# Two transformer blocks with latent, windowed and gated linear attention

A Trainium2 kernel in Tile, and a series of changes to it. Each change is traced through the code, then its result is given.

Each projection splits activations and weights into a float32r high part and a residual, and TensorE accumulates the products high·high, high·low and low·high in one PSUM bank. `w_parts` streams weight tiles by DMA into `wraw` and splits them into `whl`, and `stream`, `proj_a`, `proj_b`, `proj_m`, `proj_first` and `proj_last` consume the chunks. Attention heads, statistics and gates run as generators in `Side`, which `tick` advances between weight parts and `flush` drains before their results are read. ScalarE and VectorE evacuate the banks into the shared slots of `big` and `scr`. The framework derives the semaphore waits between conflicting accesses, and the order in which tiles of one tag take their slots, from the order in which the code writes and reads the tiles.

## The inputs

The reference program's inputs, by name, type and shape:

~~~text
x: float32 [1, 256, 2048]
positions: int32 [1, 256]
norm_attn_pre: float32 [1, 2048]
norm_attn_post: float32 [1, 2048]
w_in: float32 [1, 2048, 4160]
q_latent_norm: float32 [1, 512]
kv_latent_norm: float32 [1, 512]
w_uq: float32 [1, 512, 1536]
w_ukv: float32 [1, 512, 2048]
w_out: float32 [1, 2048, 2048]
norm_mlp_pre: float32 [1, 2048]
norm_mlp_post: float32 [1, 2048]
w_up: float32 [1, 2048, 8192]
w_down: float32 [1, 8192, 2048]
norm1_g_2: float32 [1, 2048]
w_in_2: float32 [1, 2048, 4640]
attn_q_norm_g_2: float32 [1, 128]
attn_k_norm_g_2: float32 [1, 128]
attn_sink_2: float32 [1, 8]
gla_wa2_fwd_2: float32 [1, 16, 512]
gla_ba_fwd_2: float32 [1, 512]
gla_wa2_bwd_2: float32 [1, 16, 512]
gla_ba_bwd_2: float32 [1, 512]
gla_out_norm_g_2: float32 [1, 256]
w_out_2: float32 [1, 2048, 2048]
norm2_g_2: float32 [1, 2048]
w_up_2: float32 [1, 2048, 11264]
conv_w_2: float32 [1, 3, 11264]
conv_b_2: float32 [1, 11264]
w_down_2: float32 [1, 5632, 2048]
~~~

## The kernel

This version passes the check below. Parts that the changes do not touch are left out, as marked.

~~~python
import math
from contextlib import ExitStack
import numpy as np
import concourse.bass as bass
import concourse.tile as tile
from concourse import mybir
from concourse._compat import with_exitstack
F32 = mybir.dt.float32
F32R = mybir.dt.float32r
BF16 = mybir.dt.bfloat16
I32 = mybir.dt.int32
AF = mybir.ActivationFunctionType
ALU = mybir.AluOpType
AX = mybir.AxisListType
PSUM = bass.MemoryType.PSUM
P = 128
T = 256
D = 2048
NC = 16
EPS = 1e-6
NEG = -1e30
G_PRE1, G_CQ, G_CKV, G_PRE2, G_PRE3, G_PRE4, G_BAF, G_BAB, G_CW, G_CB = (
    0, 16, 20, 24, 40, 56, 72, 76, 80, 80 + 264)
G_N = 80 + 352
A_DM, A_DC, A_CM, A_PERM, A_IROW, A_ICOL = 0, 384, 768, 1152, 1280, 1312
A_N = 1313
B_WM, B_COS, B_SIN = 0, 512, 768
B_N = 1024
def _constants():
    i = np.arange(P)[:, None]
    j = np.arange(P)[None, :]
    def causal(f):
        return np.concatenate([f(i, j), f(i + P, j), f(i + P, j + P)], axis=1)
    def count(t, s):
        d = t - s
        c = (d >= 0) & (d <= 128)
        c = c.astype(np.float32) + ((d >= 0) & (d % 4 == 0)) + ((d >= 0) & (d % 16 == 0))
        return c.astype(np.float32)
# ... lines 39 to 51 left out
    irow = np.tile(np.concatenate([inv16, inv16])[None, :], (P, 1))
# ... lines 53 to 65 left out
    cb = np.concatenate(wm + cos + sin, axis=1).astype(np.float32)
    same = (i // 64) == (j // 64)
    mf = (same & (i <= j)).astype(np.int32)
    mb = (same & (i > j)).astype(np.int32)
    cm = np.concatenate([mf, mb], axis=1).astype(np.int32)
    return np.eye(P, dtype=np.float32), ca, cb, cm
WIDTH, RATE1, RATE2 = 2, 2, 2
@with_exitstack
def tile_two_blocks(ctx: ExitStack, tc: tile.TileContext, a: dict, out: bass.AP):
    nc = tc.nc
    wraw = ctx.enter_context(tc.tile_pool(name="wraw", bufs=3))
    whl = ctx.enter_context(tc.tile_pool(name="whl", bufs=6))
    big = ctx.enter_context(tc.tile_pool(name="big", bufs=12))
    cst = ctx.enter_context(tc.tile_pool(name="cst", bufs=1))
    scr = ctx.enter_context(tc.tile_pool(name="scr", bufs=2))
    sml = ctx.enter_context(tc.tile_pool(name="sml", bufs=4))
    psb = ctx.enter_context(tc.tile_pool(name="psb", bufs=5, space=PSUM))
    drm = ctx.enter_context(tc.tile_pool(name="drm", bufs=1, space=bass.MemoryType.DRAM))
    pss = ctx.enter_context(tc.tile_pool(name="pss", bufs=3, space=PSUM))
    def slot(shape, dt, name):
        return big.tile(shape, dt, tag="s8", name=name)
    def scratch(shape, name, dt=F32):
        return scr.tile(shape, dt, tag="t2", name=name, bufs=10)
    def junk():
        return scr.tile([P, 512], BF16, tag="junk", name="junk", bufs=2)
    def col(n, name):
        return sml.tile([P, n], F32, tag="col", name=name, bufs=24)
    def bankb(name):
        return psb.tile([P, 512], F32, tag="b", name=name)
    def banks(name):
        return pss.tile([P, 512], F32, tag="s", name=name)
    def mm(ps, lhsT, rhs, start, stop):
        nc.tensor.matmul(ps, lhsT, rhs, start=start, stop=stop, skip_group_check=True)
    def flip(ps, src, start):
        nc.tensor.matmul(ps, src, ident, start=start, stop=True, is_transpose=True, skip_group_check=True)
    def bcast_rows(src, n):
        return bass.AP(tensor=src.tensor, offset=src.offset, ap=[[0, P], [1, n]])
    ident = cst.tile([P, P], F32, tag="ident", name="ident")
    gains = cst.tile([P, G_N], F32, tag="gains", name="gains")
    mhalf = cst.tile([P, 4], F32, tag="mhalf", name="mhalf")
    hpi = cst.tile([P, 1], F32, tag="hpi", name="hpi")
    one = cst.tile([P, 1], F32, tag="one", name="one")
    warm = junk()
    nc.vector.memset(warm, 0.0)
    ps = bankb("warm")
    for i in range(7):
        mm(ps, warm[:, :P], warm, True, True)
    nc.vector.memset(mhalf, -0.5)
    nc.vector.memset(one, 1.0)
    nc.vector.memset(hpi, math.pi / 2)
    nc.scalar.activation(junk()[:, :1], one, AF.Square)
    class Side:
        def __init__(self):
            self.todo, self.rate = [], 0
        def add(self, key, gen):
            self.todo.append((key, gen))
        def step(self):
            for i in range(min(WIDTH, len(self.todo))):
                try:
                    next(self.todo[i][1])
                except StopIteration:
                    del self.todo[i]
                    return
        def tick(self):
            for _ in range(self.rate):
                if self.todo:
                    self.step()
        def flush(self, keys=None):
            while any(keys is None or k in keys for k, _ in self.todo):
                self.step()
    side = Side()
    def split(hi, lo, src):
        nc.scalar.copy(hi, src)
        return nc.vector.tensor_sub(lo, src, hi.bitcast(F32))
    def rstd(ss, n, width):
        v = col(n, "v")
        nc.vector.tensor_scalar(v, ss, 1.0 / width, EPS, op0=ALU.mult, op1=ALU.add)
        r = col(n, "r")
        nc.gpsimd.tensor_tensor(r, v, mhalf[:, :n], op=ALU.pow)
        return r
    def token_sum(ps, parts, start, stop):
        n = len(parts)
        for tb in range(2):
            for i, q in enumerate(parts):
                mm(ps[:, tb:tb + 1], q[:, tb * P:(tb + 1) * P], one, start and tb == 0 and i == 0,
                   stop and i == n - 1)
    def new_T(n, name):
        tiles = [slot([P, 4, 2, T], F32R, f"{name}{j}") for j in range((n + 3) // 4)]
        return tiles
    def hl(tiles, c):
        t = tiles[c // 4]
        return t[:, c % 4, 0, :], t[:, c % 4, 1, :]
    def hl2(tiles, c):
        return tiles[c // 4][:, c % 4].rearrange("p a t -> p (a t)")
    def spread(r):
        ps = banks("spr")
        for tb in range(2):
            mm(ps[:, tb * P:(tb + 1) * P], r[:, tb:tb + 1].to_broadcast([P, P]), ident, tb == 0, True)
        return ps[:, :T]
    def gain(g):
        return gains[:, g:g + 1]
    def scaled_split(hi, lo, src, g):
        nc.scalar.activation(hi, src, AF.Copy, scale=g)
        return nc.vector.scalar_tensor_tensor(lo, src, g, hi.bitcast(F32), op0=ALU.mult, op1=ALU.subtract)
    def w_parts(nk, n, loads, pieces=1, first=False, fold=None):
        raw = wraw.tile([P, nk, n], F32, tag="raw", name="raw")
        q = nk // pieces
        for i in range(pieces):
            if first:
                fetch_xT(i, 1)
                if i == 0:
                    nc.scalar.dma_start(gains[:, :G_PRE2], a["gains"][:, :G_PRE2])
            for o, m, src in loads:
                nc.sync.dma_start(raw[:, i * q:(i + 1) * q, o:o + m],
                                  src[i * q * P:(i + 1) * q * P].rearrange("(k p) n -> p k n", p=P))
        h = nk // max(2, pieces)
        for i in range(nk // h):
            if first:
                split_xT(i)
            hi = whl.tile([P, h, n], F32R, tag="hi", name="whi")
            lo = whl.tile([P, h, n], F32R, tag="lo", name="wlo")
            r = raw[:, i * h:(i + 1) * h]
            if fold is None:
                split(hi, lo, r)
            else:
                for k in range(h):
                    scaled_split(hi[:, k], lo[:, k], r[:, k], gain(fold + i * h + k))
            yield [(i * h + k, hi[:, k], lo[:, k]) for k in range(h)]
            side.tick()
    def stream(xT, ks, loads_of, ktile=4, before=None, pieces=1, both=False, fold=None):
        nk = len(ks)
        for k0 in range(0, nk, ktile):
            kk = min(ktile, nk - k0)
            if before is not None:
                before(k0)
            for part in w_parts(kk, *loads_of(ks[k0], kk),
                                pieces=pieces if k0 == 0 else 2 if pieces > 1 and k0 == ktile else 1,
                                first=pieces > 1 and k0 == 0, fold=None if fold is None else fold + k0):
                yield [(k0 + k == 0, k0 + k == nk - 1, *hl(xT, ks[k0 + k]),
                        *([hl2(xT, ks[k0 + k])] if both else []), wh, wl) for k, wh, wl in part]
    def rows_mm(ps, tb, part, n=512):
        s = slice(tb * P, (tb + 1) * P)
        o = ps[tb][:, :n]
        for first, last, xh, xl, wh, wl in part:
            mm(o, xh[:, s], wh, first, False)
            mm(o, xh[:, s], wl, False, False)
            mm(o, xl[:, s], wh, False, last)
    def proj_b(xT, ks, loads_of, evac, n=512, before=None, fold=None):
        ps = [bankb(f"pb{tb}") for tb in range(2)]
        for part in stream(xT, ks, loads_of, before=before, fold=fold):
            for e in part:
                for tb in range(2):
                    rows_mm(ps, tb, [e], n)
        for tb in range(2):
            evac(tb, ps[tb])
    TRAIL = LEAD = 8
    def proj_last(xT, ks, loads_of, evac, done0=None, mid=None, before=None):
        ps = [bankb(f"pb{tb}") for tb in range(2)]
        held, k = [], 0
        for part in stream(xT, ks, loads_of, before=before):
            if k < len(ks) - TRAIL:
                for e in part:
                    for tb in range(2):
                        rows_mm(ps, tb, [e])
            else:
                rows_mm(ps, 0, part)
                held.append(part)
            k += len(part)
        evac(0, ps[0])
        if done0:
            done0()
        for i, part in enumerate(held):
            if i == len(held) - 1 and mid:
                mid()
            rows_mm(ps, 1, part)
        evac(1, ps[1])
    def proj_first(xT, ks, loads_of, flips, evac, n=512, fold=None):
        ps = [bankb(f"pb{tb}") for tb in range(2)]
        parts = stream(xT, ks, loads_of, fold=fold)
        got = [next(parts), next(parts)]
        flips(0, 1)
        rows_mm(ps, 0, got[0], n)
        got.append(next(parts))
        flips(0, 2)
        rows_mm(ps, 0, got[1], n)
        got.append(next(parts))
        flips(0, 3)
        rows_mm(ps, 0, got[2], n)
        flips(1, 0)
        rows_mm(ps, 0, got[3], n)
        flips(1, 1)
        rows_mm(ps, 1, got[0], n)
        rows_mm(ps, 1, got[1], n)
        flips(1, 2)
        rows_mm(ps, 1, got[2], n)
        flips(1, 3)
        rows_mm(ps, 1, got[3], n)
        for part in parts:
            for e in part:
                for tb in range(2):
                    rows_mm(ps, tb, [e], n)
        for tb in range(2):
            evac(tb, ps[tb])
    def flipper(hT, src_of, g0=None):
        def flips(tb, j):
            ps = banks("fl")
            src = src_of(tb, j)
            for i in range(4):
                flip(ps[:, i * P:(i + 1) * P], src[:, i * P:(i + 1) * P], i == 0)
            hi = hT[j][:, :, 0, tb * P:(tb + 1) * P]
            lo = hT[j][:, :, 1, tb * P:(tb + 1) * P]
            pv = ps.rearrange("p (c t) -> p c t", t=P)
            if g0 is None:
                split(hi, lo, pv)
            else:
                for i in range(4):
                    scaled_split(hi[:, i], lo[:, i], pv[:, i], gain(g0 + 4 * j + i))
        return flips
    def col4(j):
        return slice(j * 512, (j + 1) * 512)
    def mean_of(ss, n, pre, extra=None):
        t = col(1, "mt")
        nc.vector.reduce_sum(t, ss[:, :n], axis=AX.X)
        if extra is None:
            nc.vector.tensor_scalar(pre, t, 1.0 / D, EPS, op0=ALU.mult, op1=ALU.add)
        else:
            nc.vector.scalar_tensor_tensor(pre, t, 1.0 / D, extra, op0=ALU.mult, op1=ALU.add)
    def last_rstd(ss, pre):
        v = col(1, "lv")
        nc.vector.scalar_tensor_tensor(v, ss, 1.0 / D, pre, op0=ALU.mult, op1=ALU.add)
        r = col(1, "lr")
        nc.gpsimd.tensor_tensor(r, v, mhalf[:, :1], op=ALU.pow)
        return r
    def sum_squares(src, res):
        ss = col(2, "ssq")
        for tb in range(2):
            s4 = col(4, "ss4")
            for j in range(4):
                nc.scalar.activation(junk(), src[tb][:, col4(j)], AF.Square, accum_out=s4[:, j:j + 1])
                yield
            nc.vector.reduce_sum(ss[:, tb:tb + 1], s4, axis=AX.X)
            yield
        res.append(rstd(ss, 2, D))
    def proj_a(xT, ks, loads_of, evac, n=512, ktile=4, before=None, pieces=1):
        ps = [bankb(f"pa{b}") for b in range(n // 256)]
        def body(part):
            for m in range(n // P):
                o = ps[m // 2][:, (m % 2) * T:(m % 2) * T + T]
                c = slice(m * P, (m + 1) * P)
                for first, last, xh, xl, wh, wl in part:
                    mm(o, wh[:, c], xh, first and m % 2 == 0, False)
                    mm(o, wh[:, c], xl, False, False)
                    mm(o, wl[:, c], xh, False, last)
        for part in stream(xT, ks, loads_of, ktile, before, pieces):
            body(part)
        evac(ps)
    turn = [0]
    def proj_m(xT, ks, loads_of, evac, fold=None):
        turn[0] ^= 1
        ps = [banks(f"pm{b}") if turn[0] and b < 3 else bankb(f"pm{b}") for b in range(4)]
        for part in stream(xT, ks, loads_of, both=True, fold=fold):
            for m in range(4):
                for first, last, xh, xl, xb, wh, wl in part:
                    mm(ps[m], wh[:, m * P:(m + 1) * P], xb, first, last)
            for m in range(4):
                for first, last, xh, xl, xb, wh, wl in part:
                    mm(ps[m][:, T:], wl[:, m * P:(m + 1) * P], xh, False, last)
        for m in range(4):
            evac(m, ps[m][:, :T], ps[m][:, T:])
    def cols_of(w, c0, n=512):
        return lambda k, kk: (n, [(0, n, w[k * P:(k + kk) * P, c0:c0 + n])])
    def evac_hl(dst, c, ps):
        hi, lo = hl(dst, c)
        nc.scalar.copy(hi, ps)
        nc.vector.tensor_sub(lo, ps, hi.bitcast(F32))
    hT = new_T(NC, "hT")
    xT = [slot([P, 8, T], F32, f"xT{j}") for j in range(2)]
    def chunk(tiles, c, n=1):
        t = tiles[c // 8]
        return t[:, c % 8] if n == 1 else t[:, c % 8:c % 8 + n]
    def fetch_xT(k, n):
        (nc.sync if k else nc.scalar).dma_start(chunk(xT, k, n), a["xt"][k * P:(k + n) * P, :].rearrange("(k p) t -> p k t", p=P)
                          if n > 1 else a["xt"][k * P:(k + 1) * P, :])
    def split_xT(k):
        scaled_split(*hl(hT, k), chunk(xT, k), gain(G_PRE1 + k))
    def load_xT(k0):
        if k0 == 0:
            return
        for k in range(k0, k0 + 4, 2):
            fetch_xT(k, 2)
        for k in range(k0, k0 + 4):
            split_xT(k)
    def square_stats(src, width, res):
        sq = [slot([P, 8, T], F32, f"sq{j}") for j in range(2)]
        for j in range(2):
            for i in range(4):
                h = slice(2 * i, 2 * i + 2)
                nc.scalar.activation(sq[j][:, h], src[j][:, h], AF.Square)
                yield
        for i in range(2):
            h = slice(4 * i, 4 * i + 4)
            nc.vector.tensor_add(sq[0][:, h], sq[0][:, h], sq[1][:, h])
            yield
# ... lines 369 to 378 left out
    ca = cst.tile([P, A_N], F32, tag="cc", name="ca")
    trig = cst.tile([P, 2, T + 32], F32, tag="rot", name="trig")
# ... lines 381 to 422 left out
    w_in = a["w_in"]
    def before_first(k0):
        load_xT(k0)
        if k0 == 12:
            nc.sync.dma_start(ident, a["ident"])
            nc.sync.dma_start(ca, a["ca"])
            side.add("r1", square_stats(xT, D, r1))
            side.add("tables", load_tables())
    def latent(c0, g0, name, **kw):
        dst = new_T(4, name)
        rs = []
        def evac(ps):
            sq = [scratch([P, 2, T], "lsq") for _ in range(2)]
            for c in range(4):
                src = ps[c // 2][:, (c % 2) * T:(c % 2) * T + T]
                scaled_split(*hl(dst, c), src, gain(g0 + c))
                nc.scalar.activation(sq[c // 2][:, c % 2], src, AF.Square)
            nc.vector.tensor_add(sq[0], sq[0], sq[1])
            nc.vector.tensor_add(sq[0][:, 0], sq[0][:, 0], sq[0][:, 1])
            rs.append(sq[0])
        def total():
            pst = banks("lst")
            token_sum(pst, [rs[0][:, 0]], True, True)
            ss = col(2, "lss")
            nc.vector.tensor_copy(ss, pst[:, 0:2])
            return ss
        proj_a(hT, range(NC), cols_of(w_in, c0), evac, **kw)
        return dst, total
    def latent_rstd(ss):
        t = col(2, "lt")
        nc.vector.scalar_tensor_tensor(t, r1[0], 1.0 / 512, r1[0], op0=ALU.mult, op1=ALU.mult)
        nc.vector.tensor_mul(t, t, ss)
        r = rstd(t, 2, 1.0)
        nc.vector.tensor_mul(r, r, r1[0])
        return r
# ... lines 458 to 475 left out
    raw = wraw.tile([P, NC, 64], F32, tag="raw", name="raw")
    nc.sync.dma_start(raw, w_in[:, 4096:4160].rearrange("(k p) n -> p k n", p=P))
    ps = bankb("kr")
    for i in range(2):
        hi = whl.tile([P, 8, P], F32R, tag="hi", name="whi")
        lo = whl.tile([P, 8, P], F32R, tag="lo", name="wlo")
# ... lines 482 to 500 left out
    for pr in range(4):
        raw = wraw.tile([P, 4, 2, 192], F32, tag="raw", name="raw")
# ... lines 503 to 505 left out
        for i in range(2):
            hi = whl.tile([P, 2, 384], F32R, tag="hi", name="whi")
            lo = whl.tile([P, 2, 384], F32R, tag="lo", name="wlo")
# ... lines 509 to 530 left out
    mixes = {}
    def mix_for(chunk):
        j = chunk // 4
        if j not in mixes:
            mixes[j] = new_T(4, f"mix{j}_")
        return mixes[j]
    def attend(qT, kT, extra, v_of, scale, mask, cnt, chunk):
        ps = banks("sc")
        for i, (o, q0, nk) in enumerate(((0, 0, P), (P, P, T))):
# ... lines 540 to 583 left out
    def mla(h):
        return attend(qn[:, h, :], kn[:, h, :], (qrT[h // 2], krz[h % 2]),
                      lambda tb: vb[:, tb, h * P:(h + 1) * P], rq,
                      ca[:, A_CM:A_CM + 384], None, 8 + h)
# ... lines 588 to 617 left out
    def rope_heads(tb, ps, dst):
# ... lines 619 to 623 left out
        t1 = scr.tile([P, 4, 2, 16], F32, tag="rt", name="rt1", bufs=4)
        t2 = scr.tile([P, 4, 2, 16], F32, tag="rt", name="rt2", bufs=4)
# ... lines 626 to 629 left out
    def heads_T(nat, nh, dst_of):
        for h0 in range(0, nh, 2):
            ps = banks("hT")
            for h in range(2):
                for tb in range(2):
                    flip(ps[:, h * T + tb * P:h * T + (tb + 1) * P],
                         nat[tb][:, (h0 + h) * P:(h0 + h + 1) * P], h == 0 and tb == 0)
            nc.scalar.copy(dst_of(h0), ps.rearrange("p (h t) -> p h t", t=T))
    for nm in ("q", "k"):
        qkT[nm] = slot([P, 8, T], F32, f"a_{nm}T")
    def proj_qk(nm, c0, blk):
        nat = {}
        def evac(tb, ps):
            nat[tb] = scratch([P, 512], "nat")
            rope_heads(tb, ps, nat[tb])
        proj_b(hT, range(NC), cols_of(w_in, c0 + blk * 512), evac)
        heads_T(nat, 4, lambda h0: qkT[nm][:, blk * 4 + h0:blk * 4 + h0 + 2, :])
# ... lines 647 to 650 left out
    def dswa(h):
        return attend(qkT["q"][:, h, :], qkT["k"][:, h, :], None,
                      lambda tb: va[:, tb, h * P:(h + 1) * P], P ** -0.5,
                      ca[:, A_DM:A_DM + 384], ca[:, A_DC:A_DC + 384], h)
# ... lines 655 to 666 left out
    MK = [8, 9, 10, 11, 12, 13, 14, 15, 0, 1, 2, 3, 4, 5, 6, 7]
    mix = [None] * 4
    def need(k0):
        side.flush(MK[k0:k0 + 4])
        for j in mixes:
            mix[j] = mixes[j][0]
    def bank3(ps):
        return ps.rearrange("p (m t) -> p m t", t=T)
    class Post:
        def __init__(self, xN, yg, ss, pre):
            self.xN, self.yg, self.ss, self.pre = xN, yg, ss, pre
        def chain(self, tb):
            r = last_rstd(self.ss[tb][:, 3:4], self.pre[tb])
            for j in range(4):
                x = self.xN[tb][:, col4(j)]
                nc.vector.scalar_tensor_tensor(x, self.yg[tb][:, col4(j)], r, x, op0=ALU.mult, op1=ALU.add)
        def src(self, tb, j):
            return self.xN[tb][:, col4(j)]
    def sums():
        return [col(4, f"ss{tb}") for tb in range(2)], [col(1, f"pre{tb}") for tb in range(2)]
# ... lines 687 to 691 left out
        def evac(tb, ps):
            nc.scalar.activation(junk(), ps, AF.Square, accum_out=ss[tb][:, g:g + 1])
            nc.vector.tensor_mul(yg[tb][:, col4(g)], ps, gp[:, col4(g)])
            if g == 2:
                mean_of(ss[tb], 3, pre[tb])
# ... lines 697 to 703 left out
    SB = 16
    ss, pre = sums()
    for sb in range(64 // SB):
# ... lines 707 to 718 left out
        for g in range(SB // 4):
            def evac(m, main, cross):
                uf = scratch([P, T], "uf")
                t = scratch([P, T], "rl")
                nc.scalar.copy(t, cross)
                nc.vector.tensor_add(t, main, t)
                nc.vector.scalar_tensor_tensor(uf, t, 0.0, t, op0=ALU.max, op1=ALU.mult)
                split(*hl(u, 4 * g + m), uf)
            cols = cols_of(a["w_up"], (sb * SB + g * 4) * P)
            if sb == 0 and g == 0:
                uN = {}
                def evac_rows(tb, ps):
                    t = scratch([P, 512], "rl")
                    uN[tb] = scratch([P, 512], "un")
                    nc.scalar.activation(t, ps, AF.Relu)
                    nc.vector.scalar_tensor_tensor(uN[tb], ps, 0.0, t, op0=ALU.max, op1=ALU.mult)
                def flip_rows():
                    f = flipper(u, lambda tb, j: uN[tb])
                    for tb in range(2):
                        f(tb, 0)
                        yield
                proj_first(hT, range(NC), cols, flips, evac_rows, fold=G_PRE2)
                side.rate = 1
                side.add("r2", sum_squares(xN, r2))
                side.add("u", flip_rows())
            else:
                proj_m(hT, range(NC), cols, evac, fold=G_PRE2)
        if sb == 0:
            side.flush(["u"])
        if end:
            hT = new_T(NC, "hT")
            post = Post(xN, acc, ss, pre)
            flips = flipper(hT, post.src, G_PRE3)
        for g in range(4):
            def evac(tb, ps):
                o = acc[tb][:, col4(g)]
                if sb == 0:
                    nc.scalar.copy(o, ps)
                    return
                nc.vector.tensor_add(o, ps, o)
                if end:
                    nc.scalar.activation(junk(), o, AF.Square, accum_out=ss[tb][:, g:g + 1])
                    nc.vector.tensor_mul(o, o, gp[:, col4(g)])
                    if g == 2:
                        mean_of(ss[tb], 3, pre[tb], e4[:, tb:tb + 1])
            cols = lambda k, kk: (512, [(0, 512, a["w_down"][(sb * SB + k) * P:(sb * SB + k + kk) * P, col4(g)])])
            if end and g == 3:
                proj_last(u, range(SB), cols, evac, lambda: post.chain(0), lambda: flips(0, 0))
                post.chain(1)
            else:
                proj_b(u, range(SB), cols, evac)
    r3 = []
    cb_t = cst.tile([P, B_N], F32, tag="cc", name="cb_t")
    nc.sync.dma_start(cb_t, a["cb"])
    cm_t = cst.tile([P, 2 * P], I32, tag="cm", name="cm_t")
    nc.sync.dma_start(cm_t, a["cm"])
    rows = cst.tile([P, 128 + 128 + 256 + 8], F32, tag="rows", name="rows")
    gq, gk, go, snk = rows[:, 0:128], rows[:, 128:256], rows[:, 256:512], rows[:, 512:520]
    for dst, nm, n in ((gq, "attn_q_norm_g_2", 128), (gk, "attn_k_norm_g_2", 128),
                       (go, "gla_out_norm_g_2", 256), (snk, "attn_sink_2", 8)):
        nc.sync.dma_start(dst, bcast_rows(a[nm], n))
    misc = slot([P, 2, 4, T], F32, "misc")
    wa2 = misc[0:32, 1].rearrange("p (d h) t -> p d (h t)", d=2)
    nc.vector.memset(misc[0:32, 1], 0.0)
    nc.sync.dma_start(wa2[0:16, 0, :], a["gla_wa2_fwd_2"])
    nc.sync.dma_start(wa2[16:32, 1, :], a["gla_wa2_bwd_2"])
    def swapped(t):
        v = t.rearrange("p (a b) -> p a b", b=64)
        return v[:, ::-1, :]
    rts = cst.tile([P, 2, 2, 2, P], F32, tag="rot", name="rts")
    rt = {}
    for i, (nm, g) in enumerate((("q", gq), ("k", gk))):
        rt[nm] = rts[:, i]
        for tb in range(2):
            nc.vector.tensor_mul(rt[nm][:, 0, tb, :], cb_t[:, B_COS + tb * P:B_COS + (tb + 1) * P], g)
            nc.vector.tensor_mul(rt[nm][:, 1, tb, :].rearrange("p (a b) -> p a b", b=64),
                                 cb_t[:, B_SIN + tb * P:B_SIN + (tb + 1) * P].rearrange("p (a b) -> p a b", b=64),
                                 swapped(g))
    w_in2 = a["w_in_2"]
    vg = slot([P, 2, 1024], F32, "vg")
    x2 = drm.tile([T, D], F32, name="x2")
    vg0 = {}
    proj_first(hT, range(NC), cols_of(w_in2, 2560), flips, vg0.__setitem__)
    side.rate = 1
    side.add("r3", sum_squares(xN, r3))
    for tb in range(2):
        nc.sync.dma_start(x2[tb * P:(tb + 1) * P, :], xN[tb])
    side.flush(["r3"])
    r3q = col(2, "r3q")
    nc.vector.scalar_tensor_tensor(r3q, r3[0], 1.0 / P, r3[0], op0=ALU.mult, op1=ALU.mult)
    r3row = scratch([P, T], "r3row")
    nc.scalar.copy(r3row, spread(r3[0]))
    r3 = [r3[0][:, tb:tb + 1] for tb in range(2)]
    for tb in range(2):
        nc.scalar.activation(vg[:, tb, 0:512], vg0[tb], AF.Copy, scale=r3[tb])
    def norm_rope(nm, tb, src, nh, dst):
        n = nh * P
# ... lines 816 to 841 left out
    qkg = slot([P, 2, 4, T], F32, "qkg")
    def kg_evac(ps):
        for b in range(2):
            nc.vector.tensor_mul(qkg[:, 1, 2 * b:2 * b + 2, :], bank3(ps[b]),
                                 r3row.unsqueeze(1).to_broadcast([P, 2, T]))
    kv = slot([P, 8, T], F32, "kv2")
    kaT = kv[:, 0:2, :]
    vw = kv[:, 2:4, :]
    lrN = kv[:, 4, 0:64].rearrange("p (b n) -> p b n", b=2)
    lrT = kv[0:32, 5, :]
    kan = {tb: scratch([P, 512], "kan") for tb in range(2)}
    pst = [bankb("ka0"), bankb("ka1"), bankb("kb0"), bankb("kb1")]
    psq = [bankb("qg0"), banks("qg1")]
    side.rate = 1
    for k0 in range(0, NC, 4):
        rows_ = slice(k0 * P, (k0 + 4) * P)
        for n, loads in ((272, [(0, 272, w_in2[rows_, 1024:1296])]),
                         (272, [(0, 240, w_in2[rows_, 1296:1536]), (240, 32, w_in2[rows_, 4608:4640])]),
                         (512, [(0, 512, w_in2[rows_, 1536:2048])])):
            for part in w_parts(4, n, loads):
                part = [(k0 + k == 0, k0 + k == NC - 1, *hl(hT, k0 + k), wh, wl) for k, wh, wl in part]
                if n == 512:
                    for m in range(4):
                        o = psq[m // 2][:, (m % 2) * T:(m % 2) * T + T]
                        c = slice(m * P, (m + 1) * P)
                        for first, last, xh, xl, wh, wl in part:
                            mm(o, wh[:, c], xh, first and m % 2 == 0, False)
                            mm(o, wh[:, c], xl, False, False)
                            mm(o, wl[:, c], xh, False, last)
                    continue
                half = 0 if len(loads) == 1 else 1
                for first, last, xh, xl, wh, wl in part:
                    for tb in range(2):
                        o = pst[2 * half + tb][:, :272]
                        s = slice(tb * P, (tb + 1) * P)
                        mm(o, xh[:, s], wh, first, False)
                        mm(o, xh[:, s], wl, False, False)
                        mm(o, xl[:, s], wh, False, last)
    for b in range(2):
        nc.scalar.copy(qkg[:, 0, 2 * b:2 * b + 2, :], bank3(psq[b]))
    nc.vector.scalar_tensor_tensor(qkg[:, 0], qkg[:, 0], P ** -0.5, r3row.unsqueeze(1).to_broadcast([P, 4, T]),
                                   op0=ALU.mult, op1=ALU.mult)
    for tb in range(2):
        for dst, src in ((vw[:, tb, 0:16], pst[tb][:, 256:272]), (vw[:, tb, 16:256], pst[2 + tb][:, 0:240]),
                         (lrN[:, tb, :], pst[2 + tb][:, 240:272])):
            nc.scalar.activation(dst, src, AF.Copy, scale=r3[tb])
    def k_heads():
        for tb in range(2):
            yield from norm_rope("k", tb, pst[tb][:, :256], 2, kan[tb][:, :256])
            yield
        heads_T(kan, 2, lambda h0: kaT)
        ready.append("k")
    ready = []
    side.add("k", k_heads())
    ps = banks("lrT")
    for tb in range(2):
        mm(ps[:32, tb * P:(tb + 1) * P], lrN[:, tb, :], ident, tb == 0, True)
    nc.scalar.copy(lrT, ps[:32, :T])
    zz = slot([P, 4, 2, T], F32, "zz")
    az = slot([P, 4, 2, T], F32, "az")
    def decay():
        for h in range(4):
            ps = banks("z")
            for d in range(2):
                mm(ps[:, d * T:(d + 1) * T], wa2[:, d, h * P:(h + 1) * P], lrT, d == 0, True)
            for d, g0 in ((0, G_BAF), (1, G_BAB)):
                ba = gains[:, g0 + h:g0 + h + 1]
                nc.scalar.activation(az[:, h, d, :], ps[:, d * T:(d + 1) * T], AF.Abs, bias=ba)
                yield
                nc.vector.tensor_scalar(zz[:, h, d, :], ps[:, d * T:(d + 1) * T], ba, 0.0, op0=ALU.add, op1=ALU.min)
        azf = az.rearrange("p h d t -> p (h d t)")
        zzf = zz.rearrange("p h d t -> p (h d t)")
        yield
        pieces = [slice(i * 512, (i + 1) * 512) for i in range(4)]
        for s in pieces:
            ins = nc.scalar.activation(azf[:, s], azf[:, s], AF.Exp, scale=-1.0)
            yield
        for s in pieces:
            with tc.issue_after(ins.ins):
                nc.scalar.activation(azf[:, s], azf[:, s], AF.Ln, bias=one)
            yield
            nc.vector.tensor_sub(zzf[:, s], zzf[:, s], azf[:, s])
        ready.append("z")
    side.rate = RATE2
    side.add("z", decay())
    proj_a(hT, range(NC), cols_of(w_in2, 2048), kg_evac)
    sm64 = misc[:, 0]
    nc.vector.memset(sm64, 1.0)
    nc.vector.memset(sm64[:, 0, 0:T:64], 0.0)
    nc.vector.memset(sm64[:, 1, 63:T:64], 0.0)
    nc.vector.memset(sm64[:, 2, 0:T:128], 0.0)
    nc.vector.memset(sm64[:, 3, 127:T:128], 0.0)
    att = slot([P, 4, 512], F32, "att")
    IG = 1.0 / 16.0
# ... lines 936 to 1005 left out
    def window(h):
        g = h // 4
        while f"q{g}" not in ready or "k" not in ready:
            yield
        ps = banks("wsc")
        for tb in range(2):
            mm(ps[:, tb * T:(tb + 1) * T], qaT[:, h, tb * P:(tb + 1) * P], kaT[:, g, :], tb == 0, True)
        s = scratch([P, 512], "ws")
        nc.vector.scalar_tensor_tensor(s, ps, P ** -0.5, cb_t[:, B_WM:B_WM + 512], op0=ALU.mult, op1=ALU.add)
        yield
        m = col(2, "wm")
        nc.vector.reduce_max(m, s.rearrange("p (b n) -> p b n", b=2), axis=AX.X)
        nm = col(2, "wnm")
        nc.vector.tensor_scalar(nm, m, snk[:, h:h + 1], -1.0, op0=ALU.max, op1=ALU.mult)
        yield
        e = scratch([P, 512], "we")
        sm = col(2, "wsm")
        es = col(2, "wes")
        nc.scalar.activation(es, nm, AF.Exp, bias=snk[:, h:h + 1])
        for tb in range(2):
            r = slice(tb * T, (tb + 1) * T)
            nc.scalar.activation(e[:, r], s[:, r], AF.Exp, bias=nm[:, tb:tb + 1], accum_out=sm[:, tb:tb + 1])
        yield
        rs = col(2, "wrs")
        nc.vector.tensor_add(sm, sm, es)
        nc.vector.reciprocal(rs, sm)
        for tb in range(2):
            r = slice(tb * T, (tb + 1) * T)
            nc.vector.tensor_scalar(e[:, r], e[:, r], rs[:, tb:tb + 1], None, op0=ALU.mult)
        yield
        pt = banks("wpt")
        for sb in range(2):
            for tb in range(2):
                flip(pt[:, sb * T + tb * P:sb * T + (tb + 1) * P],
                     e[:, tb * T + sb * P:tb * T + (sb + 1) * P], sb == 0 and tb == 0)
        yield
        pT = scratch([P, 512], "wpT")
        nc.scalar.copy(pT, pt)
        yield
        po = banks("wpo")
        for sb in range(2):
            mm(po[:, :T], vw[:, sb, g * P:(g + 1) * P], pT[:, sb * T:(sb + 1) * T], sb == 0, sb == 1)
        yield
        evac_hl(mix_for(h), h % 4, po[:, :T])
    for blk in range(2):
        def q_heads(blk, src):
            nat = {}
            for tb in range(2):
                nat[tb] = scratch([P, 512], "nat")
                yield from norm_rope("q", tb, src[tb], 4, nat[tb])
                yield
            heads_T(nat, 4, lambda h0: qaT[:, blk * 4 + h0:blk * 4 + h0 + 2, :])
            ready.append(f"q{blk}")
        src = {}
        proj_b(hT, range(NC), cols_of(w_in2, blk * 512), src.__setitem__)
        side.add(f"q{blk}", q_heads(blk, src))
        for h in range(4):
            side.add(4 * blk + h, window(4 * blk + h))
    sg = slot([P, 2, 1024], F32, "sg")
    for blk in range(2):
        def evac(tb, ps):
            o = sg[:, tb, blk * 512:(blk + 1) * 512]
            nc.scalar.activation(o, ps, AF.Silu, scale=r3[tb])
            o = o.rearrange("p (h e) -> p h e", e=T)
            nc.vector.tensor_mul(o, o, go.unsqueeze(1).to_broadcast([P, 2, T]))
        proj_b(hT, range(NC), cols_of(w_in2, 3584 + blk * 512), evac)
    def gla_out(h):
        po = banks("gpo")
        for tb in range(2):
            for sb in range(2):
                mm(po[:, tb * T:(tb + 1) * T], att[:, h, sb * T + tb * P:sb * T + (tb + 1) * P],
                   vg[:, sb, h * 256:(h + 1) * 256], tb == 0 and sb == 0, sb == 1)
        yield
        ss = col(2, "gss")
        for tb in range(2):
            nc.scalar.activation(junk()[:, :T], po[:, tb * T:(tb + 1) * T], AF.Square, accum_out=ss[:, tb:tb + 1])
        yield
        r = rstd(ss, 2, T)
        yield
        og = scratch([P, 2, T], "og")
        for tb in range(2):
            nc.vector.scalar_tensor_tensor(og[:, tb, :], po[:, tb * T:(tb + 1) * T], r[:, tb:tb + 1],
                                           sg[:, tb, h * 256:(h + 1) * 256], op0=ALU.mult, op1=ALU.mult)
        yield
        ps = banks("ogT")
        for c in range(2):
            for tb in range(2):
                flip(ps[:, c * T + tb * P:c * T + (tb + 1) * P], og[:, tb, c * P:(c + 1) * P],
                     c == 0 and tb == 0)
        yield
        mt = mix_for(8 + 2 * h)[0]
        c0 = 2 * (h % 2)
        pv = ps.rearrange("p (c t) -> p c t", t=T)
        nc.scalar.copy(mt[:, c0:c0 + 2, 0, :], pv)
        nc.vector.tensor_sub(mt[:, c0:c0 + 2, 1, :], pv, mt[:, c0:c0 + 2, 0, :].bitcast(F32))
    xN = [slot([P, D], F32, f"xm{tb}") for tb in range(2)]
    for tb in range(2):
        nc.sync.dma_start(xN[tb], x2[tb * P:(tb + 1) * P, :])
    side.flush([f"g{h}" for h in range(4)])
    for h in range(2):
        side.add(8 + h, gla_out(h))
    proj_b(hT, range(NC), cols_of(w_in2, 3072),
           lambda tb, ps: nc.scalar.activation(vg[:, tb, 512:1024], ps, AF.Copy, scale=r3[tb]))
    for h in range(2, 4):
        side.add(8 + h, gla_out(h))
    MK = list(range(NC))
    def need(k0):
        side.flush([k for k in MK[k0:k0 + 4] if k < 8] + [8 + (k - 8) // 2 for k in MK[k0:k0 + 4] if k >= 8])
        for j in mixes:
            mix[j] = mixes[j][0]
    ss, pre = sums()
    hT = new_T(NC, "hT")
    z = {}
    def chain4(tb):
        r = last_rstd(ss[tb][:, 3:4], pre[tb])
        for j in range(4):
            z[tb, j] = scratch([P, 512], "z")
            nc.vector.tensor_scalar(z[tb, j], xN[tb][:, col4(j)], r, None, op0=ALU.mult)
    flips = flipper(hT, lambda tb, j: z[tb, j])
    for g in range(4):
        def evac(tb, ps):
            o = xN[tb][:, col4(g)]
            nc.vector.tensor_add(o, ps, o)
            nc.scalar.activation(junk(), o, AF.Square, accum_out=ss[tb][:, g:g + 1])
            if g == 2:
                mean_of(ss[tb], 3, pre[tb])
        if g < 3:
            proj_b(mix, MK, cols_of(a["w_out_2"], g * 512), evac, before=need)
        else:
            side.rate = 0
            proj_last(mix, MK, cols_of(a["w_out_2"], g * 512), evac, lambda: chain4(0), lambda: flips(0, 0))
            chain4(1)
    DF = 5632
    def conv(ps, cc, dst):
        w = [gains[:, G_CW + i * 88 + cc:G_CW + i * 88 + cc + 1] for i in range(3)]
        b = gains[:, G_CB + cc:G_CB + cc + 1]
        nc.scalar.activation(dst, ps, AF.Identity, bias=b, scale=w[1])
        nc.vector.scalar_tensor_tensor(dst[:, 1:T], ps[:, 0:T - 1], w[0], dst[:, 1:T], op0=ALU.mult, op1=ALU.add)
        nc.vector.scalar_tensor_tensor(dst[:, 0:T - 1], ps[:, 1:T], w[2], dst[:, 0:T - 1], op0=ALU.mult, op1=ALU.add)
    c0 = 0
    for sbn in (16, 16, 12):
        u = new_T(sbn, "u2")
        last = c0 + sbn == 44
        for g in range(sbn // 2):
            gv = {}
            f0 = (c0 + 2 * g) * P
            def loads(k, kk):
                r = slice(k * P, (k + kk) * P)
                return 512, [(0, T, a["w_up_2"][r, f0:f0 + T]), (T, T, a["w_up_2"][r, DF + f0:DF + f0 + T])]
            def gate(m, main, u=u, gv=gv, g=g, c0=c0):
# ... lines 1156 to 1169 left out
            def evac(m, main, cross):
                us = scratch([P, T], "us")
                nc.scalar.copy(us, cross)
                nc.vector.tensor_add(us, main, us)
                gate(m, us)
            if c0 + g == 0:
                uN = {}
                def evac_rows(tb, ps):
                    uN[tb] = scratch([P, 512], "un")
                    nc.scalar.copy(uN[tb], ps)
# ... lines 1180 to 1197 left out
            def evac(tb, ps):
                o = xN[tb][:, col4(g)]
                for i in range(2 if last and g == 3 else 1):
                    n = 256 if last and g == 3 else 512
                    s = slice(i * n, (i + 1) * n)
                    nc.vector.tensor_add(o[:, s], ps[:, s], o[:, s])
                    if last:
                        nc.sync.dma_start(out[tb * P:(tb + 1) * P, g * 512 + i * n:g * 512 + (i + 1) * n], o[:, s])
# ... lines 1206 to 1211 left out
_WEIGHTS = ("w_in", "w_uq", "w_ukv", "w_out", "w_up", "w_down", "w_in_2", "w_out_2", "w_up_2", "w_down_2",
            "gla_wa2_fwd_2", "gla_wa2_bwd_2")
_ROWS = ("attn_q_norm_g_2", "attn_k_norm_g_2", "gla_out_norm_g_2",
         "attn_sink_2", "norm_attn_post", "norm_mlp_post")
_COLS = ("norm_attn_pre", "q_latent_norm", "kv_latent_norm", "norm_mlp_pre", "norm1_g_2", "norm2_g_2",
         "gla_ba_fwd_2", "gla_ba_bwd_2", "conv_w_2", "conv_b_2")
def kernel(**inputs):
# ... lines 1219 to 1233 left out
    for name, v in arrays.items():
        feed[f"in_{name}"] = v
        aps[name] = nc.dram_tensor(f"in_{name}", v.shape, mybir.dt.from_np(v.dtype), kind="ExternalInput").ap()
    out = nc.dram_tensor("out_0", (T, D), F32, kind="ExternalOutput").ap()
# ... lines 1238 to 1242 left out
~~~

## The check

Each version is built for the chip and then run in the instruction-level simulator with its race detector on. The run must end, and the outputs must be finite and agree with the reference within bounds. A version can fail by a data race (a PSUM bank conflict among them), a semaphore race, a deadlock, NaN or inf, wrong values, a read of memory that it has not written, or a refusal by the build. The simulator fills memory that was never written with NaN and refuses most reads of bytes that still belong to an earlier tile. Tile gives a tile its slot at its first write; tiles of one tag take their slots in the order in which the code first writes them, while other ready work may be reordered; a deadlock over slots is found when the kernel is built.

## Change 1, to the kernel above

~~~diff
--- before.py
+++ after.py
@@ -105,11 +105,7 @@
     mhalf = cst.tile([P, 4], F32, tag="mhalf", name="mhalf")
     hpi = cst.tile([P, 1], F32, tag="hpi", name="hpi")
     one = cst.tile([P, 1], F32, tag="one", name="one")
-    warm = junk()
-    nc.vector.memset(warm, 0.0)
-    ps = bankb("warm")
-    for i in range(7):
-        mm(ps, warm[:, :P], warm, True, True)
+    nc.sync.dma_start(gains[:, :G_PRE2], a["gains"][:, :G_PRE2])
     nc.vector.memset(mhalf, -0.5)
     nc.vector.memset(one, 1.0)
     nc.vector.memset(hpi, math.pi / 2)
@@ -173,8 +169,6 @@
         for i in range(pieces):
             if first:
                 fetch_xT(i, 1)
-                if i == 0:
-                    nc.scalar.dma_start(gains[:, :G_PRE2], a["gains"][:, :G_PRE2])
             for o, m, src in loads:
                 nc.sync.dma_start(raw[:, i * q:(i + 1) * q, o:o + m],
                                   src[i * q * P:(i + 1) * q * P].rearrange("(k p) n -> p k n", p=P))
~~~

The change removes the seven matmuls on `warm` with their tile and bank, and issues the load of `gains[:, :G_PRE2]` from `nc.sync` at the start instead of from `nc.scalar` inside `w_parts`. Two things are to be checked: whether every read of `gains[:, :G_PRE2]` is ordered behind the moved load, and whether every later accumulation group starts correctly in its bank without the `warm` matmuls.

`G_PRE2` is 24, so the load covers columns 0 to 23, which are `G_PRE1`, `G_CQ` and `G_CKV`. Their printed readers are `split_xT`, through `gain(G_PRE1 + k)`, and the `evac` of `latent`, through `gain(g0 + c)`. The load now stands before `class Side`, earlier in the code than both. The framework records it as the writer of those bytes and makes each reader wait for the DMA's completion, whichever queue issued it. The order holds.

The seven matmuls put zeros into a bank that no printed line reads. The Trainium skill's PSUM page says that a matmul with the start flag clears the written-bits of its whole bank in the quadrants it writes, and that one without it overwrites where the bit is clear. `rows_mm` and `proj_m` pass `first` on their opening matmul. `proj_a` passes `first and m % 2 == 0`, so the even m clears the bank and the odd m overwrites its clear half. `token_sum` starts only at tb 0, i 0, and `spread` and the printed callers of `flip` start at their first piece. None of these groups inherits bits from `warm`.

Verdict: it passes the check.

Result: the version passed the check.

## Change 2, on top of change 1

~~~diff
--- before.py
+++ after.py
@@ -112,7 +112,7 @@
     nc.scalar.activation(junk()[:, :1], one, AF.Square)
     class Side:
         def __init__(self):
-            self.todo, self.rate = [], 0
+            self.todo, self.rate, self.fine, self.width = [], 0, False, WIDTH
         def add(self, key, gen):
             self.todo.append((key, gen))
         def step(self):
@@ -184,8 +184,10 @@
             else:
                 for k in range(h):
                     scaled_split(hi[:, k], lo[:, k], r[:, k], gain(fold + i * h + k))
-            yield [(i * h + k, hi[:, k], lo[:, k]) for k in range(h)]
-            side.tick()
+            step = 1 if side.fine else h
+            for k0 in range(0, h, step):
+                yield [(i * h + k, hi[:, k], lo[:, k]) for k in range(k0, k0 + step)]
+                side.tick()
     def stream(xT, ks, loads_of, ktile=4, before=None, pieces=1, both=False, fold=None):
         nk = len(ks)
         for k0 in range(0, nk, ktile):
@@ -319,11 +321,10 @@
         ps = [banks(f"pm{b}") if turn[0] and b < 3 else bankb(f"pm{b}") for b in range(4)]
         for part in stream(xT, ks, loads_of, both=True, fold=fold):
             for m in range(4):
+                c = slice(m * P, (m + 1) * P)
                 for first, last, xh, xl, xb, wh, wl in part:
-                    mm(ps[m], wh[:, m * P:(m + 1) * P], xb, first, last)
-            for m in range(4):
-                for first, last, xh, xl, xb, wh, wl in part:
-                    mm(ps[m][:, T:], wl[:, m * P:(m + 1) * P], xh, False, last)
+                    mm(ps[m], wh[:, c], xb, first, last)
+                    mm(ps[m][:, T:], wl[:, c], xh, False, last)
         for m in range(4):
             evac(m, ps[m][:, :T], ps[m][:, T:])
     def cols_of(w, c0, n=512):
@@ -338,7 +339,7 @@
         t = tiles[c // 8]
         return t[:, c % 8] if n == 1 else t[:, c % 8:c % 8 + n]
     def fetch_xT(k, n):
-        (nc.sync if k else nc.scalar).dma_start(chunk(xT, k, n), a["xt"][k * P:(k + n) * P, :].rearrange("(k p) t -> p k t", p=P)
+        nc.sync.dma_start(chunk(xT, k, n), a["xt"][k * P:(k + n) * P, :].rearrange("(k p) t -> p k t", p=P)
                           if n > 1 else a["xt"][k * P:(k + 1) * P, :])
     def split_xT(k):
         scaled_split(*hl(hT, k), chunk(xT, k), gain(G_PRE1 + k))
@@ -916,7 +917,7 @@
             yield
             nc.vector.tensor_sub(zzf[:, s], zzf[:, s], azf[:, s])
         ready.append("z")
-    side.rate = RATE2
+    side.fine, side.width = True, 3
     side.add("z", decay())
     proj_a(hT, range(NC), cols_of(w_in2, 2048), kg_evac)
     sm64 = misc[:, 0]
@@ -1126,7 +1127,7 @@
         if g < 3:
             proj_b(mix, MK, cols_of(a["w_out_2"], g * 512), evac, before=need)
         else:
-            side.rate = 0
+            side.rate, side.fine, side.width = 0, False, WIDTH
             proj_last(mix, MK, cols_of(a["w_out_2"], g * 512), evac, lambda: chain4(0), lambda: flips(0, 0))
             chain4(1)
     DF = 5632
~~~

The change adds `side.fine`, which makes `w_parts` yield single chunks, adds `side.width`, drops the `RATE2` setting, interleaves the `proj_m` matmuls, and issues every `fetch_xT` from `nc.sync`. Two things are to be checked: whether `w_parts` with `side.fine` set yields each chunk once in a form its consumers accept, and whether side chains still write their results before the main line reads them.

With four chunks and `pieces` 1, h is 2. Under `side.fine` the inner loop takes k0 = 0 and 1, and each yield is a one-element list with index `i * h + k`, so indices 0 to 3 appear once. `proj_b` and the `body` of `proj_a` only iterate over `part`; in `body` chunk 0 still starts each bank at the even m before the odd m writes. `proj_first` on columns 2560 precedes the setting, and `proj_last` on `w_out_2` follows its reset.

`Side.step` still reads `WIDTH`, which is 2, so `side.width` decides nothing. The rate stays at 1 from `side.rate = 1`: four yields give four steps per weight tile, as two yields at rate 2 did. Reads stay guarded by `side.flush`, by `need`, and by the `ready` loop in `window`.

In `proj_m` the main matmul of chunk 0 starts all 512 columns before the cross matmul adds to `ps[m][:, T:]`, and TensorE completes matmuls in program order. The chunk 0 load keeps its completion wait.

Verdict: it passes the check.

Result: the version passed the check.

## Change 3, on top of change 1

This one passes the check and is taken as given; later changes start from it.

~~~diff
--- before.py
+++ after.py
@@ -338,7 +338,7 @@
         t = tiles[c // 8]
         return t[:, c % 8] if n == 1 else t[:, c % 8:c % 8 + n]
     def fetch_xT(k, n):
-        (nc.sync if k else nc.scalar).dma_start(chunk(xT, k, n), a["xt"][k * P:(k + n) * P, :].rearrange("(k p) t -> p k t", p=P)
+        nc.sync.dma_start(chunk(xT, k, n), a["xt"][k * P:(k + n) * P, :].rearrange("(k p) t -> p k t", p=P)
                           if n > 1 else a["xt"][k * P:(k + 1) * P, :])
     def split_xT(k):
         scaled_split(*hl(hT, k), chunk(xT, k), gain(G_PRE1 + k))
~~~

## Change 4, on top of change 3

~~~diff
--- before.py
+++ after.py
@@ -260,7 +260,7 @@
                     rows_mm(ps, tb, [e], n)
         for tb in range(2):
             evac(tb, ps[tb])
-    def flipper(hT, src_of, g0=None):
+    def flipper(hT, src_of):
         def flips(tb, j):
             ps = banks("fl")
             src = src_of(tb, j)
@@ -269,11 +269,7 @@
             hi = hT[j][:, :, 0, tb * P:(tb + 1) * P]
             lo = hT[j][:, :, 1, tb * P:(tb + 1) * P]
             pv = ps.rearrange("p (c t) -> p c t", t=P)
-            if g0 is None:
-                split(hi, lo, pv)
-            else:
-                for i in range(4):
-                    scaled_split(hi[:, i], lo[:, i], pv[:, i], gain(g0 + 4 * j + i))
+            split(hi, lo, pv)
         return flips
     def col4(j):
         return slice(j * 512, (j + 1) * 512)
@@ -300,7 +296,7 @@
             nc.vector.reduce_sum(ss[:, tb:tb + 1], s4, axis=AX.X)
             yield
         res.append(rstd(ss, 2, D))
-    def proj_a(xT, ks, loads_of, evac, n=512, ktile=4, before=None, pieces=1):
+    def proj_a(xT, ks, loads_of, evac, n=512, ktile=4, before=None, pieces=1, fold=None):
         ps = [bankb(f"pa{b}") for b in range(n // 256)]
         def body(part):
             for m in range(n // P):
@@ -310,7 +306,7 @@
                     mm(o, wh[:, c], xh, first and m % 2 == 0, False)
                     mm(o, wh[:, c], xl, False, False)
                     mm(o, wl[:, c], xh, False, last)
-        for part in stream(xT, ks, loads_of, ktile, before, pieces):
+        for part in stream(xT, ks, loads_of, ktile, before, pieces, fold=fold):
             body(part)
         evac(ps)
     turn = [0]
@@ -319,11 +315,10 @@
         ps = [banks(f"pm{b}") if turn[0] and b < 3 else bankb(f"pm{b}") for b in range(4)]
         for part in stream(xT, ks, loads_of, both=True, fold=fold):
             for m in range(4):
+                c = slice(m * P, (m + 1) * P)
                 for first, last, xh, xl, xb, wh, wl in part:
-                    mm(ps[m], wh[:, m * P:(m + 1) * P], xb, first, last)
-            for m in range(4):
-                for first, last, xh, xl, xb, wh, wl in part:
-                    mm(ps[m][:, T:], wl[:, m * P:(m + 1) * P], xh, False, last)
+                    mm(ps[m], wh[:, c], xb, first, last)
+                    mm(ps[m][:, T:], wl[:, c], xh, False, last)
         for m in range(4):
             evac(m, ps[m][:, :T], ps[m][:, T:])
     def cols_of(w, c0, n=512):
@@ -742,7 +737,7 @@
         if end:
             hT = new_T(NC, "hT")
             post = Post(xN, acc, ss, pre)
-            flips = flipper(hT, post.src, G_PRE3)
+            flips = flipper(hT, post.src)
         for g in range(4):
             def evac(tb, ps):
                 o = acc[tb][:, col4(g)]
@@ -792,7 +787,7 @@
     vg = slot([P, 2, 1024], F32, "vg")
     x2 = drm.tile([T, D], F32, name="x2")
     vg0 = {}
-    proj_first(hT, range(NC), cols_of(w_in2, 2560), flips, vg0.__setitem__)
+    proj_first(hT, range(NC), cols_of(w_in2, 2560), flips, vg0.__setitem__, fold=G_PRE3)
     side.rate = 1
     side.add("r3", sum_squares(xN, r3))
     for tb in range(2):
@@ -852,7 +847,7 @@
         for n, loads in ((272, [(0, 272, w_in2[rows_, 1024:1296])]),
                          (272, [(0, 240, w_in2[rows_, 1296:1536]), (240, 32, w_in2[rows_, 4608:4640])]),
                          (512, [(0, 512, w_in2[rows_, 1536:2048])])):
-            for part in w_parts(4, n, loads):
+            for part in w_parts(4, n, loads, fold=G_PRE3 + k0):
                 part = [(k0 + k == 0, k0 + k == NC - 1, *hl(hT, k0 + k), wh, wl) for k, wh, wl in part]
                 if n == 512:
                     for m in range(4):
@@ -894,6 +889,11 @@
     zz = slot([P, 4, 2, T], F32, "zz")
     az = slot([P, 4, 2, T], F32, "az")
     def decay():
+        ps = banks("lrT")
+        for tb in range(2):
+            mm(ps[:32, tb * P:(tb + 1) * P], lrN[:, tb, :], ident, tb == 0, True)
+        nc.scalar.copy(lrT, ps[:32, :T])
+        yield
         for h in range(4):
             ps = banks("z")
             for d in range(2):
@@ -918,7 +918,7 @@
         ready.append("z")
     side.rate = RATE2
     side.add("z", decay())
-    proj_a(hT, range(NC), cols_of(w_in2, 2048), kg_evac)
+    proj_a(hT, range(NC), cols_of(w_in2, 2048), kg_evac, fold=G_PRE3)
     sm64 = misc[:, 0]
     nc.vector.memset(sm64, 1.0)
     nc.vector.memset(sm64[:, 0, 0:T:64], 0.0)
@@ -1051,7 +1051,7 @@
             heads_T(nat, 4, lambda h0: qaT[:, blk * 4 + h0:blk * 4 + h0 + 2, :])
             ready.append(f"q{blk}")
         src = {}
-        proj_b(hT, range(NC), cols_of(w_in2, blk * 512), src.__setitem__)
+        proj_b(hT, range(NC), cols_of(w_in2, blk * 512), src.__setitem__, fold=G_PRE3)
         side.add(f"q{blk}", q_heads(blk, src))
         for h in range(4):
             side.add(4 * blk + h, window(4 * blk + h))
@@ -1062,7 +1062,7 @@
             nc.scalar.activation(o, ps, AF.Silu, scale=r3[tb])
             o = o.rearrange("p (h e) -> p h e", e=T)
             nc.vector.tensor_mul(o, o, go.unsqueeze(1).to_broadcast([P, 2, T]))
-        proj_b(hT, range(NC), cols_of(w_in2, 3584 + blk * 512), evac)
+        proj_b(hT, range(NC), cols_of(w_in2, 3584 + blk * 512), evac, fold=G_PRE3)
     def gla_out(h):
         po = banks("gpo")
         for tb in range(2):
@@ -1099,7 +1099,7 @@
     for h in range(2):
         side.add(8 + h, gla_out(h))
     proj_b(hT, range(NC), cols_of(w_in2, 3072),
-           lambda tb, ps: nc.scalar.activation(vg[:, tb, 512:1024], ps, AF.Copy, scale=r3[tb]))
+           lambda tb, ps: nc.scalar.activation(vg[:, tb, 512:1024], ps, AF.Copy, scale=r3[tb]), fold=G_PRE3)
     for h in range(2, 4):
         side.add(8 + h, gla_out(h))
     MK = list(range(NC))
~~~

The change moves the `G_PRE3` gain from `flipper` into the weights through `fold`, repeats the `lrT` computation inside `decay`, and interleaves the `proj_m` matmuls. Two things are to be checked: whether every product of this `hT` with `w_in2` carries the `G_PRE3` gain exactly once with the matching column, and whether `lrT` is written from a complete `lrN` before any matmul reads it.

`flips` now calls `split(hi, lo, pv)`, so `hT` holds plain x. The consumers with `w_in2` are `proj_first` at 2560, the `pst`/`psq` loop over 1024 to 2047 and 4608 to 4639, `proj_a` at 2048, and `proj_b` at `blk * 512`, at `3584 + blk * 512` and at 3072. Together they cover columns 0 to 4639, and each passes `G_PRE3` once. `stream` adds its k0 to `fold`, the loop passes `G_PRE3 + k0`, and `gain(fold + i * h + k)` is the column of the chunk paired with that weight row. The gain enters once.

`lrN` is written for both tb before `side.add("z", decay())`, and a generator runs only when stepped. The diff does not delete the main line's own `lrT` matmuls and copy, so the main line still fills `lrT`; `decay` fills it again from the same `lrN`, and its `wa2` matmuls come after that copy.

In `proj_m` the chunk 0 main matmul starts all 512 columns before the cross matmul adds to the upper half, in TensorE's program order.

Verdict: it passes the check.

Result: the version passed the check.

## Change 5, on top of change 3

~~~diff
--- before.py
+++ after.py
@@ -1051,7 +1051,7 @@
             heads_T(nat, 4, lambda h0: qaT[:, blk * 4 + h0:blk * 4 + h0 + 2, :])
             ready.append(f"q{blk}")
         src = {}
-        proj_b(hT, range(NC), cols_of(w_in2, blk * 512), src.__setitem__)
+        proj_b(hT, range(NC), cols_of(w_in2, blk * 512), src.__setitem__, fold=G_PRE3)
         side.add(f"q{blk}", q_heads(blk, src))
         for h in range(4):
             side.add(4 * blk + h, window(4 * blk + h))
~~~

The change passes `fold=G_PRE3` to the `proj_b` calls that project columns `blk * 512` of `w_in2`, so their weight rows are multiplied by `gains` columns. Two things are to be checked: whether the chunk order of `range(NC)` pairs each weight row with its own `G_PRE3` column, and whether the product handed to `q_heads` carries that gain exactly once, given what `flips` writes to `hT`.

`stream` passes `fold + k0` to `w_parts`, with k0 = 0, 4, 8, 12. There h is 2, and part element `i * h + k` is scaled by `gain(fold + i * h + k)`. Since `ks` is `range(NC)`, the weight rows of chunk c are multiplied by column `G_PRE3` + c and paired with `hl(xT, c)`. The pairing is right.

The `hT` handed to these calls was written by `flips`, which is `flipper(hT, post.src, G_PRE3)`. That function takes the branch with `scaled_split(hi[:, i], lo[:, i], pv[:, i], gain(g0 + 4 * j + i))`, so chunk c of `hT` already holds x·g. `rows_mm` now multiplies it by w·g, and `src[tb]` receives the sum of x·g²·w over 2048 rows in place of x·g·w.

The gain is the input `norm1_g_2` and varies along the contracted rows, so no per-token normalisation of the queries cancels it. `q_heads` puts the distorted queries into `qaT`, `window` forms its scores from them, and the weights, `mix`, the `w_out_2` projection and the output follow the wrong scores.

Verdict: it gives wrong values.

Result: the version gave wrong values.

~~~text
output 0 (1, 256, 2048): relative error 3.172e-02 (under 2e-2 is asked for); farthest at (0, 116, 1629): -48.89581298828125 for -58.62189865112305
~~~
